# A change to a kernel

A Trainium2 kernel in raw Bass for eight cores. Each change is traced through the code before it is run; then its result is given, and at the end why.

## The inputs

From the reference program:

~~~python
D_MODEL = 1024
BATCH = 4
SEQ = 4096
DEPTH = 1
DN_HEADS = 4
DN_HEAD_K = 128
DN_HEAD_V = 128
DN_CONV = 4
DN_CHUNK = 64
DF_HEADS = 4
DF_HEAD = 64
DF_BLOCK = 128
ROPE_THETA = 500000.0
ROPE_DIM = DF_HEAD // 4
FFN_DIM = 2816
FFN_CONV = 3
EPS = 1e-6
POS_OFFSET_MAX = 1024
DN_QK = DN_HEADS * DN_HEAD_K
DN_V = DN_HEADS * DN_HEAD_V
DF_QK = 2 * DF_HEADS * DF_HEAD
DF_V = DF_HEADS * 2 * DF_HEAD
MIX_WIDTH = DN_V + DF_V
IN_SIZES = (DN_QK, DN_QK, DN_V, DN_V, DN_HEADS, DN_HEADS, DF_QK, DF_QK, DF_V)
IN_WIDTH = sum(IN_SIZES)
IN_SPLITS = tuple(sum(IN_SIZES[:i + 1]) for i in range(len(IN_SIZES) - 1))
def setup_inputs(seed: int = 0) -> dict:
    key = jax.random.key(seed)
    ks = jax.random.split(key, 24)
    f32 = jnp.float32
    L = DEPTH
    def nrm(k, shape, scale):
        return jax.random.normal(k, shape, f32) * scale
    def gain(k, n):
        return 1.0 + 0.02 * jax.random.normal(k, (L, n), f32)
    x = jax.random.normal(ks[0], (BATCH, SEQ, D_MODEL), f32)
    offset = jax.random.randint(ks[1], (BATCH, 1), 0, POS_OFFSET_MAX, dtype=jnp.int32)
    positions = offset + jnp.arange(SEQ, dtype=jnp.int32)[None, :]
    dt = jnp.exp(jax.random.uniform(ks[2], (L, DN_HEADS), f32, math.log(1e-3), math.log(1e-1)))
    dn_dt_bias = dt + jnp.log(-jnp.expm1(-dt))
    dn_a_log = jnp.log(jax.random.uniform(ks[3], (L, DN_HEADS), f32, 1.0, 16.0))
    return {
        'x': x,
        'positions': positions,
        'norm1_w': gain(ks[4], D_MODEL),
        'w_in': nrm(ks[5], (L, D_MODEL, IN_WIDTH), D_MODEL ** -0.5),
        'dn_conv_w': nrm(ks[6], (L, DN_CONV, 2 * DN_QK + DN_V), DN_CONV ** -0.5),
        'dn_a_log': dn_a_log,
        'dn_dt_bias': dn_dt_bias,
        'dn_norm_w': gain(ks[7], DN_HEAD_V),
        'df_q_norm_w': gain(ks[8], DF_HEAD),
        'df_k_norm_w': gain(ks[9], DF_HEAD),
        'df_lambda_q1': nrm(ks[10], (L, DF_HEAD), 0.1),
        'df_lambda_k1': nrm(ks[11], (L, DF_HEAD), 0.1),
        'df_lambda_q2': nrm(ks[12], (L, DF_HEAD), 0.1),
        'df_lambda_k2': nrm(ks[13], (L, DF_HEAD), 0.1),
        'df_subln_w': gain(ks[14], 2 * DF_HEAD),
        'w_out': nrm(ks[15], (L, MIX_WIDTH, D_MODEL), MIX_WIDTH ** -0.5),
        'norm2_w': gain(ks[16], D_MODEL),
        'w_up': nrm(ks[17], (L, D_MODEL, 2 * FFN_DIM), D_MODEL ** -0.5),
        'ffn_conv_w': nrm(ks[18], (L, FFN_CONV, 2 * FFN_DIM), FFN_CONV ** -0.5),
        'ffn_conv_b': nrm(ks[19], (L, 2 * FFN_DIM), 0.02),
        'w_down': nrm(ks[20], (L, FFN_DIM, D_MODEL), FFN_DIM ** -0.5),
    }
~~~

## The kernel

This version passes the check below. Parts that the changes do not touch are left out, as marked.

~~~python
import contextlib
import math
import numpy as np
import ml_dtypes
import concourse.bass as bass
import concourse.mybir as mybir
from concourse.bass_utils import run_bass_kernel_spmd
F32 = mybir.dt.float32
BF16 = mybir.dt.bfloat16
I32 = mybir.dt.int32
F32R = mybir.dt.float32r
ALU = mybir.AluOpType
# ... lines 13 to 15 left out
NB = 32
OB0 = 15
NOB = 17
D = 1024
# ... lines 20 to 24 left out
    def __init__(self, sem, events, step=1):
        self.sem = sem
        self.at = {}
# ... lines 28 to 33 left out
        self.pools = {p: [[0.0, ()] for _ in range(n)] for p, n in pools.items()}
    def step(self, key, engine, ns, rank, after=(), banks=(), table=None, late=100):
        self.steps[key] = (engine, ns, rank, after, banks, table, late)
    def run(self):
        self.order, self.engine, self.bank, self.freed, self.end = {}, {}, {}, {}, {}
        steps = self.steps
        left, follow = {}, {}
        for key, (engine, ns, rank, after, banks, table, late) in steps.items():
# ... lines 42 to 101 left out
def build_program():
# ... lines 103 to 111 left out
    nw_d = din("nw", [2, D], F32)
# ... lines 113 to 119 left out
    P, A, V, G, SP = nc.tensor, nc.scalar, nc.vector, nc.gpsimd, nc.sync
# ... lines 121 to 125 left out
    def sb(stack, name, shape, dt, side=None):
        return stack.enter_context(nc.sbuf_tensor(name, shape, dt, side=side))
    def bufs(stack, name, n, shape, dt):
        return [sb(stack, "%s_%d" % (name, i), shape, dt) for i in range(n)]
# ... lines 130 to 158 left out
    ph = contextlib.ExitStack()
# ... lines 160 to 168 left out
    xnT = sb(ph, "xnT", [128, 8 * 512], BF16)
# ... lines 170 to 182 left out
    MR = bufs(ph, "MR", 3, [128, 1024], F32R)
# ... lines 184 to 211 left out
    mixB = sb(rs_, "mixB", [128, NOB * 512], BF16, side="right")
    at = contextlib.ExitStack()
    qTd = sb(at, "qTd", [128, 4 * 2048], BF16)
    qTh = sb(at, "qTh", [128, 4 * 4], BF16)
    kTd = sb(at, "kTd", [128, 4 * 4096], BF16)
    Vd = sb(at, "Vd", [128, NB * 512], BF16)
# ... lines 218 to 225 stand in the diff
    turn_in = bufs(ph, "turn_in", 2, [128, 512], BF16)
    turn_out = bufs(ph, "turn_out", 2, [128, 512], BF16)
    u1 = sb(ph, "u1", [128, 512], F32)
# ... lines 229 to 232 left out
    df_v = banks(ph, "dfv", 2)
    ph.close()
    ph = contextlib.ExitStack()
# ... lines 236 to 243 stand in the diff
    rms = sb(ph, "rms", [128, 512], F32)
    osqd = sb(ph, "osqd", [128, 512], BF16)
# ... lines 246 to 249 left out
    FT = [(0, 384), (384, 384), (768, 384), (1152, 384), (1536, 384), (1920, 128)]
    NFT = len(FT)
    fh = contextlib.ExitStack()
    HT0 = 16
    HTW = HT0 + 2048
    hnT = sb(fh, "hnT", [128, 8 * HTW], BF16)
# ... lines 256 to 278 stand in the diff
    fh.close()
    def wup(pas, i, w, k):
# ... lines 281 to 308 left out
    plan = Plan({"proj": 2, "core": 6})
# ... lines 310 to 314 left out
        tt = b // 4
        at = b - 6.5
# ... lines 317 to 324 left out
    for tt in TTS:
        at = 4 * tt - 4.8
# ... lines 327 to 372 left out
    for tt in TTS:
        e = end_of_tile(tt)
        old = [(s_, e) for s_ in ("kd", "E1", "E2", "qd", "X", "Su")] if tt >= 2 else []
        at = 4 * tt - 2.9
# ... lines 377 to 381 left out
        tt = c // 4
        k_in = [("mu", tt, cc) for cc in KC]
        q_in = [("mu", tt, cc) for cc in QC]
        at = c - 2.6
# ... lines 386 to 421 left out
        at = c - 0.3
# ... lines 423 to 439 left out
    on = {e: tally("dn_" + e, plan.order[e]) for e in ("pe", "act", "dve", "pool")}
    wdn_in = {w: sem("wdn_in_" + w) for w in "gkvqz"}
    wdn_first = {}
    for tt in TTS:
# ... lines 444 to 448 left out
    def done(*key):
        t = on[plan.engine[key]]
        return t.sem, t.at[key]
# ... lines 452 to 454 left out
    NDF = len(df_items)
    df_last = {tt: n for n, (tt, cc) in enumerate(df_items)}
    df_first = {tt: min(n for n in range(NDF) if df_items[n][0] == tt) for tt in TTS}
    def df_cols(n):
        tt, cc = df_items[n]
        return 510 if tt == 3 and cc < 4 else 0
    def v_blocks(n):
        at = {}
        for tt in TTS:
# ... lines 464 to 467 left out
    NGR = NDF // 4
# ... lines 469 to 483 left out
    turn_put = [sem("turn_put%d" % i) for i in range(2)]
    halo_zero = sem("halo_zero")
    xs_out = sem("xs_out")
# ... lines 487 to 491 left out
    df_pe = tally("df_pe", ev)
    ev = []
    df_walk(lambda n: ev.append(("sqd", n)), lambda n: ev.extend([("ln", n), ("rs", n)]), lambda b: ev.append(("v", b)), lambda g: None)
    df_act = tally("df_act", ev)
# ... lines 496 to 498 left out
    df_dve = tally("df_dve", ev)
# ... lines 500 to 503 left out
        tt, cc = df_items[4 * g]
# ... lines 505 to 510 left out
        tt, cc = df_items[n]
# ... lines 512 to 517 left out
    groups = [None] + [(hp, 512 * gq, 16 + 4 * gq) for hp in range(4) for gq in range(4)]
    NG = len(groups)
    pairs = [(g, kb) for g in range(1, NG) for kb in range(groups[g][2] + 4)]
# ... lines 521 to 526 stand in the diff
        g, kb = pairs[p]
        return max(0, (kb - groups[g][2]) * 128)
    def at_walk(halo_score, score, halo_value, value, den, ms):
# ... lines 530 to 533 left out
        for t in range(NP + 11):
            if t + 3 < NP:
# ... lines 536 to 538 left out
            if 1 <= t <= NP:
# ... lines 540 to 547 left out
    at_pe = tally("at_pe", ev)
    uses = [e for e in ev if e[0] not in ("O", "hO")]
    use_n = {e: n for n, e in enumerate(uses)}
    at_act = tally("at_act", [a for e in uses for a in {"hS": [("hP",)], "S": [("P",) + e[1:]], "den": [("dl",) + e[1:], ("dr",) + e[1:]], "ms": [("ml",) + e[1:], ("mr",) + e[1:]]}[e[0]]])
# ... lines 552 to 566 left out
    at_dve = tally("at_dve", ev)
# ... lines 568 to 587 left out
    w2_in = sem("w2_in")
# ... lines 589 to 591 left out
    hT_in = [sem("hT_in%d" % i) for i in range(2)]
    o_act = tally("o_act", [e for ob in range(NOB + 1) for e in
                            ([(s, ob) for s in ("sq", "ln", "rs")] if ob < NOB else []) + ([("hnT", 0)] if ob == 2 else [])])
    o_dve = tally("o_dve", [e for ob in range(NOB + 1) for e in
# ... lines 596 to 603 left out
        for pas in range(2):
# ... lines 605 to 616 left out
    ff_downs = [(pas, ob) for pas in range(2) for ob in range(16)]
# ... lines 618 to 622 left out
    f_act = tally("f_act", [e for n, p in enumerate(ff_pairs + [None]) for e in
                            ([("ac0",) + p, ("ac1",) + p] if p else []) + ([("sg",) + ff_pairs[n - 1]] if n > 0 else [])])
    ev = []
    for n in range(len(ff_pairs) + 1):
        if n < len(ff_pairs):
            ev += [("c",) + ff_pairs[n] + (j, w) for j in (1, 0) for w in range(2)]
        if n > 0:
            pas, tt, i = ff_pairs[n - 1]
            ev.append(("act", pas, tt, i))
            if i == DEFER - 1 and n > DEFER:
                ev += [("res",) + e + (h,) for e in down_of(*((pas, tt - 1) if tt > 0 else (pas - 1, NFT - 1))) for h in range(2)]
    f_dve = tally("f_dve", ev + [("res",) + e + (h,) for e in down_of(1, NFT - 1) for h in range(2)])
    def last_down(pas, tt):
        return ("dn", pas, FT[tt][0] // 128 + FT[tt][1] // 128 - 1, 1)
# ... lines 637 to 642 stand in the diff
        return proj_ps[plan.bank[key][0]]
    def core_bank(*key, i=0):
        return core_ps[plan.bank[key][i]]
    def pe_bank_free(*key):
        for k in plan.freed[key]:
# ... lines 648 to 742 left out
    def pe_q(c, r):
        L, mr = Lt[c % 3], MR[c % 3]
# ... lines 745 to 836 left out
    PE_STEPS = {"cs": pe_cs, "xT": pe_xT, "gb": pe_gb, "pj": pe_pj, "vT": pe_vT, "nm": pe_nm, "fr": pe_fr, "ro": pe_ro, "kk": pe_kk, "mT": pe_mT, "q": pe_q,
                "r2": pe_r2, "eb": pe_eb, "qk": pe_qk, "W": pe_W, "V": pe_V, "S": pe_S, "O": pe_O, "on": pe_on}
    def pe_dn():
        for kind, *i in plan.order["pe"]:
            PE_STEPS[kind](*i)
    def pe_df_proj(n):
        tt, cc = df_items[n]
# ... lines 844 to 847 left out
            P.wait_ge(wdf_in["k"], 16 * 8)
        if cc == 0 and tt == 3:
# ... lines 850 to 855 stand in the diff
    def pe_df_norm(n):
        a0 = df_cols(n)
# ... lines 858 to 863 stand in the diff
        if b == 0:
# ... lines 865 to 870 stand in the diff
    def pe_df_turn(g):
        a0 = df_a0(g)
# ... lines 873 to 881 stand in the diff
                ins = P.matmul(ps[:, c:c + 4], lhsT=kTd[:, hp * 4096 + kb * 128:hp * 4096 + (kb + 1) * 128], rhs=qTh[:, hp * 4:hp * 4 + 4], start=(c == 0), stop=(c == 252))
        ins.then_inc(at_pe.sem, 1)
    def pe_score(p):
        g, kb = pairs[p]
        hp, q0, kd = groups[g]
        off = pair_off(p)
# ... lines 888 to 893 stand in the diff
        ins.then_inc(at_pe.sem, 1)
    def pe_halo_value():
        P.wait_ge(at_dve.sem, at_dve.at[("hm",)])
        for hp in range(4):
            for kb in range(16):
                ins = P.matmul(pO[:, hp * 4:hp * 4 + 4], lhsT=Vd[:, kb * 512 + hp * 128:kb * 512 + (hp + 1) * 128], rhs=hPT[:, kb * 16 + hp * 4:kb * 16 + hp * 4 + 4], start=(hp == 0 and kb == 0), stop=(hp == 3 and kb == 15))
        ins.then_inc(at_pe.sem, 1)
    def pe_value(p):
        g, kb = pairs[p]
        hp, q0, kd = groups[g]
        off = pair_off(p)
        if kb >= kd:
            P.wait_ge(at_dve.sem, at_dve.at["m", p])
        else:
            P.wait_ge(at_act.sem, at_act.at["P", p])
        if kb == 0:
            P.wait_ge(at_dve.sem, at_dve.at["raw", g - 1])
        for m in range(2):
            ins = P.matmul(pO[:, m * 512 + off:(m + 1) * 512], lhsT=Vd[:, kb * 512 + hp * 128:kb * 512 + (hp + 1) * 128], rhs=PT[p % NPT][:, m * 512 + off:(m + 1) * 512], start=(kb == 0), stop=(kb == kd + 3))
        ins.then_inc(at_pe.sem, 1)
    def pe_den(g):
        ps = slot(("den", g))
        P.wait_ge(at_act.sem, slot_free(("den", g)))
        if g == 0:
            P.wait_ge(at_dve.sem, at_dve.at[("hm",)])
            for kb in range(16):
                ins = P.matmul(ps[:, 0:16], lhsT=pval[:, :], rhs=hPT[:, kb * 16:(kb + 1) * 16], start=(kb == 0), stop=(kb == 15))
        else:
            P.wait_ge(at_dve.sem, at_dve.at["acc", g_last[g]])
# ... lines 923 to 926 left out
        ins.then_inc(at_pe.sem, 1)
    def pe_ms(g):
        n = 8 if g == 0 else 512
        P.wait_ge(at_act.sem, slot_free(("ms", g)))
        P.wait_ge(at_pool.sem, at_pool.at["sq", g])
        P.matmul(slot(("ms", g))[:, 0:n], lhsT=ones128, rhs=osqd[:, 0:n], start=True, stop=True).then_inc(at_pe.sem, 1)
    def pe_wo(ob):
        for half in range(2):
# ... lines 935 to 940 stand in the diff
            ins.then_inc(o_pe.sem, 1)
    def pe_hT():
        P.wait_ge(o_dve.sem, o_dve.at["hn", 0])
        for k in range(8):
            ins = P.transpose(out=wo_pb[0][:, k * 128:k * 128 + 2], in_=hn[0][rows(0), k * 128:(k + 1) * 128], identity=identb[rows(0), rows(0)])
        ins.then_inc(o_pe.sem, 1)
    def pe_ff_up(pas, tt, i):
        t0, N = FT[tt]
# ... lines 949 to 954 stand in the diff
            for w in range(2):
                P.wait_ge(f_dve.sem, f_dve.at[("c",) + ff_pairs[n - 3] + (0, w)])
        for w in range(2):
            ps = up_ps[(2 * n + w) % 6]
            for k in range(8):
                ins = P.matmul(ps[:, 0:N + 2], lhsT=wup(pas, i, w, k), rhs=hnT[:, k * HTW + HT0 - 2 + t0:k * HTW + HT0 + t0 + N], start=(k == 0), stop=(k == 7))
            ins.then_inc(f_pe.sem, 1)
    def pe_ff_down(pas, tt):
# ... lines 963 to 965 left out
        for ob, j in ff_blocks(tt):
            for half in range(2):
                if (pas, ob) != (0, 0):
                    P.wait_ge(f_dve.sem, f_dve.at["res", *ff_downs[ff_dn[pas, ob] - 1], half])
                for i in range(11):
                    ins = P.matmul(dn_ps2[half][:, :], lhsT=actT[(pas * NFT + tt) % 2][i][:, j * 128:(j + 1) * 128], rhs=Wd[:, i * 1024 + half * 512:i * 1024 + (half + 1) * 512], start=(i == 0), stop=(i == 10))
                ins.then_inc(f_pe.sem, 1)
# ... lines 973 to 991 stand in the diff
            A.wait_ge(*done("xT", b - 2))
        if b >= 4:
            A.wait_ge(*done("xn", b - 4))
        signal(A.activation(out=xn[b % 2][:], in_=xt[b % 3][:], func=AF.Square, accum_out=ss[b % 4][:, 0:1]), "sq", b)
    def act_xln(b):
        A.wait_ge(*done("sq", b))
        signal(A.activation(out=ss[b % 4][:, 1:2], in_=ss[b % 4][:, 0:1], func=AF.Ln, bias=EPS, scale=1.0 / D), "xln", b)
    def act_xrs(b):
        A.wait_ge(*done("xln", b))
        signal(A.activation(out=ss[b % 4][:, 2:3], in_=ss[b % 4][:, 1:2], func=AF.Exp, scale=-0.5), "xrs", b)
    def act_xnT(b):
        tt, j = b // 4, b % 4
        A.wait_ge(*done("xT", b))
        if j == 0 and tt > 0:
            A.wait_ge(xs_out, 16 * tt)
            A.wait_ge(*done("gb", tt - 1))
            A.wait_ge(*done("pj", tt - 1, tile_chains(tt - 1)[-1]))
        signal(A.activation(out=xnT3[:, :, j * 128:(j + 1) * 128], in_=as_bf(proj_bank("xT", b)).rearrange("p (k t) -> p k t", k=8), func=AF.Copy), "xnT", b)
# ... lines 1010 to 1012 left out
        signal(A.activation(out=s_[:, 16:32], in_=s_[:, 0:16], func=AF.Exp), "ge1", tt)
# ... lines 1014 to 1016 left out
        signal(A.activation(out=s_[:, 32:48], in_=s_[:, 16:32], func=AF.Ln, bias=1.0), "gsp", tt)
# ... lines 1018 to 1020 left out
        signal(A.activation(out=small[tt % 2][:, 48:64].rearrange("p (j c) -> p j c", c=4), in_=ps3[:, :, 4:8], func=AF.Exp, scale=-1.0), "ge2", tt)
# ... lines 1022 to 1024 left out
        signal(A.activation(out=s_[:, 64:80], in_=s_[:, 48:64], func=AF.Ln, bias=1.0), "gbl", tt)
    def act_gbt(tt):
        A.wait_ge(*done("gbl", tt))
        signal(A.activation(out=bbuf[:, tt * 16:tt * 16 + 16], in_=small[tt % 2][:, 64:80], func=AF.Exp, scale=-1.0), "gbt", tt)
# ... lines 1029 to 1034 left out
        signal(A.activation(out=d3, in_=proj_bank("pj", tt, cc)[:, c0:512].rearrange("p (b t) -> p b t", t=128), func=AF.Silu), "zs", tt, cc)
# ... lines 1036 to 1043 left out
        signal(A.activation(out=stg[n % 3][:, p0 + 3:515], in_=proj_bank("pj", tt, cc)[:, p0:512], func=AF.Copy), "st", tt, cc)
# ... lines 1045 to 1061 left out
        signal(A.activation(out=rsb[m % 3][:, c0:512], in_=proj_bank("nm", tt, cc)[:, c0:512], func=AF.Ln, bias=EPS, scale=1.0), "ln", tt, cc)
# ... lines 1063 to 1082 left out
        signal(A.activation(out=sc[tt % 2][:, 0:64], in_=core_bank("cs", tt)[:, 0:64], func=AF.Exp), "sx", tt)
# ... lines 1084 to 1086 left out
        signal(A.activation(out=sc[tt % 2][:, 80:112], in_=core_bank("cs", tt)[:, 48:80], func=AF.Copy), "sy", tt)
# ... lines 1088 to 1099 left out
    def half(bank, s):
# ... lines 1101 to 1105 left out
        signal(A.activation(out=m_of(c), in_=heads(core_bank("mT", c)[:, :]), func=AF.Copy), "M0", c)
# ... lines 1107 to 1109 left out
        signal(A.activation(out=m_of(c), in_=heads(core_bank("q", c, 0)[:, :]), func=AF.Copy), "me", c)
    def act_ma(c, r):
        A.wait_ge(*done("q", c, r))
        signal(A.activation(out=m_of(c)[:, 0:2, :], in_=half(core_bank("q", c, r), 0), func=AF.Copy), "ma", c, r)
# ... lines 1114 to 1116 left out
        signal(A.activation(out=m_of(c)[:, 2:4, :], in_=half(core_bank("q", c, r, i=1), 0), func=AF.Copy), "mb", c, r)
    def act_le(c, r):
        A.wait_ge(*done("q", c, r))
        signal(A.activation(out=Lt[c % 3][:], in_=core_bank("q", c, r, i=2 if r < 5 else 1)[:, :], func=AF.Copy), "le", c, r)
# ... lines 1121 to 1134 left out
        signal(A.activation(out=vn[c % 2][:], in_=core_bank("V", c)[:, :], func=AF.Copy), "vn", c)
# ... lines 1136 to 1141 left out
        signal(A.activation(out=Sbf[c % 2][:], in_=S32[:], func=AF.Copy), "Sb", c)
# ... lines 1143 to 1146 left out
        signal(A.activation(out=osq[:], in_=core_bank("O", c)[:, :], func=AF.Square), "o2", c)
# ... lines 1148 to 1151 left out
        signal(A.activation(out=rsO[:], in_=core_bank("on", c)[:, :], func=AF.Ln, bias=EPS, scale=1.0), "ol", c)
    def act_or(c):
        A.wait_ge(*done("ol", c))
        signal(A.activation(out=rsO[:], in_=rsO[:], func=AF.Exp, scale=-0.5), "or", c)
# ... lines 1156 to 1164 left out
        A.wait_ge(rp_dve.sem, rp_dve.at["sb"])
        A.activation(out=rtab, in_=rfrac, func=AF.Sin, scale=6.2831).then_inc(rp_act, 1)
    def act_df_proj(n):
        a0 = df_cols(n)
        A.wait_ge(df_pe.sem, df_pe.at["proj", n])
        A.activation(out=sqd[n % 2][:, a0:512], in_=df_ps[n % 4][:, a0:512], func=AF.Square).then_inc(df_act.sem, 1)
    def act_df_norm(n):
        a0 = df_cols(n)
        A.wait_ge(df_pe.sem, df_pe.at["pn", n])
        if n >= 2:
            A.wait_ge(df_dve.sem, df_dve.at["qn", n - 2])
        A.activation(out=rsd[n % 2][:, a0:512], in_=dn_nrm[0][:, a0:512], func=AF.Ln, bias=EPS, scale=1.0).then_inc(df_act.sem, 1)
        A.wait_ge(df_act.sem, df_act.at["ln", n])
        A.activation(out=rsd[n % 2][:, a0:512], in_=rsd[n % 2][:, a0:512], func=AF.Exp, scale=-0.5).then_inc(df_act.sem, 1)
    def act_df_values(b):
        A.wait_ge(df_pe.sem, df_pe.at["v", b])
        A.activation(out=Vd[:, b * 512:(b + 1) * 512], in_=df_v[b % 2][:, :], func=AF.Copy).then_inc(df_act.sem, 1)
    def act_halo():
        A.wait_ge(at_pe.sem, at_pe.at[("hS",)])
        A.activation(out=hPT[:], in_=slot(("hS",))[:, 0:256], func=AF.Exp, scale=0.125).then_inc(at_act.sem, 1)
    def act_exp(p):
        off = pair_off(p)
        A.wait_ge(at_pe.sem, at_pe.at["S", p])
        if p >= NPT:
            A.wait_ge(at_pe.sem, at_pe.at["O", p - NPT])
            A.wait_ge(at_dve.sem, at_dve.at["acc", p - NPT])
        if off == 0:
            A.activation(out=PT[p % NPT][:], in_=slot(("S", p))[:], func=AF.Exp, scale=0.125).then_inc(at_act.sem, 1)
        else:
            A.activation(out=both(PT[p % NPT])[:, :, off:512], in_=both(slot(("S", p)))[:, :, off:512], func=AF.Exp, scale=0.125).then_inc(at_act.sem, 1)
    def act_den(g):
# ... lines 1196 to 1201 stand in the diff
    def act_ms(g):
        n = 8 if g == 0 else 512
        A.wait_ge(at_pe.sem, at_pe.at["ms", g])
        A.activation(out=rms[:, 0:n], in_=slot(("ms", g))[:, 0:n], func=AF.Ln, bias=EPS, scale=1.0).then_inc(at_act.sem, 1)
        A.wait_ge(at_act.sem, at_act.at["ml", g])
        A.activation(out=rms[:, 0:n], in_=rms[:, 0:n], func=AF.Exp, scale=-0.5).then_inc(at_act.sem, 1)
    def act_hn(ob):
        s_ = hss[ob % 3]
        A.wait_ge(o_dve.sem, o_dve.at["res", ob, 1])
        if ob > 0:
            A.wait_ge(o_act.sem, o_act.at["sq", ob - 1])
        if ob >= 3:
            A.wait_ge(o_dve.sem, o_dve.at["hn", ob - 3])
        r = rows(ob)
        A.activation(out=hsq[r, :], in_=hr[ob % 3][r, :], func=AF.Square, accum_out=s_[r, 0:1]).then_inc(o_act.sem, 1)
        A.wait_ge(o_act.sem, o_act.at["sq", ob])
        A.activation(out=s_[r, 1:2], in_=s_[r, 0:1], func=AF.Ln, bias=EPS, scale=1.0 / D).then_inc(o_act.sem, 1)
        A.wait_ge(o_act.sem, o_act.at["ln", ob])
        A.activation(out=s_[r, 2:3], in_=s_[r, 1:2], func=AF.Exp, scale=-0.5).then_inc(o_act.sem, 1)
    def act_hnT():
        A.wait_ge(o_pe.sem, o_pe.at["hT", 0])
        A.activation(out=hnT3[:, :, HT0 - 2:HT0], in_=wo_pb[0][:, :].rearrange("p (k t) -> p k t", k=8)[:, :, 0:2], func=AF.Copy).then_inc(o_act.sem, 1)
    def act_ff_up(pas, tt, i):
        t0, N = FT[tt]
        n = ff_n[pas, tt, i]
        for w in range(2):
# ... lines 1228 to 1230 left out
            if n >= 3:
                old = ff_pairs[n - 3]
                if w == 0:
                    A.wait_ge(f_act.sem, f_act.at[("sg",) + old])
                A.wait_ge(f_dve.sem, f_dve.at[("act",) + old])
            A.activation(out=uacc[n % 3][w][:, 0:N], in_=up_ps[(2 * n + w) % 6][:, 2:N + 2], func=AF.Identity, scale=pp[:, wc + 2:wc + 3], bias=pp[:, 204 + c:205 + c]).then_inc(f_act.sem, 1)
    def act_ff_gate(pas, tt, i):
        n = ff_n[pas, tt, i]
        N = FT[tt][1]
# ... lines 1240 to 1242 left out
        A.activation(out=sgt[n % 2][:, 0:N], in_=uacc[n % 3][0][:, 0:N], func=AF.Silu).then_inc(f_act.sem, 1)
    def act_program():
        A.wait_ge(pp_in, 16)
        A.activation(out=misc[:, 0:4], in_=pp[:, 248:252], func=AF.Exp).then_inc(setup.sem, 1)
# ... lines 1247 to 1269 stand in the diff
        V.wait_ge(*done("xrs", b))
        if b >= 2:
            V.wait_ge(*done("xT", b - 2))
        signal(V.scalar_tensor_tensor(out=xn[b % 2][:], in0=xt[b % 3][:], scalar=ss[b % 4][:, 2:3], in1=w1r[:], op0=ALU.mult, op1=ALU.mult), "xn", b)
# ... lines 1274 to 1280 left out
        signal(V.tensor_tensor(out=small[tt % 2][:, 0:16].rearrange("p (j c) -> p j c", c=4), in0=ps3[:, :, 0:4], in1=pp[:, 252:256].unsqueeze(1).broadcast_to([128, 4, 4]), op=ALU.add), "dt", tt)
    def dve_g(tt):
        V.wait_ge(*done("gsp", tt))
        signal(V.tensor_tensor(out=gbuf[:, tt * 16:tt * 16 + 16].rearrange("p (j c) -> p j c", c=4), in0=small[tt % 2][:, 32:48].rearrange("p (j c) -> p j c", c=4), in1=misc[:, 0:4].unsqueeze(1).broadcast_to([128, 4, 4]), op=ALU.mult), "g", tt)
    def dve_lb(tt):
        V.wait_ge(*done("gbl", tt))
        signal(V.tensor_scalar(out=lbuf[:, tt * 16:tt * 16 + 16], in0=small[tt % 2][:, 64:80], scalar1=-1.0, scalar2=None, op0=ALU.mult), "lb", tt)
    def dve_tap(j, tt, cc):
        n = conv_n[tt, cc]
        c0 = first_col(tt, cc)
        sg, ac = stg[n % 3], acc[n % 6]
# ... lines 1292 to 1310 left out
        signal(V.tensor_tensor(out=d3, in0=as_bf(proj_bank("vT", tt, cc))[:, 0:512].rearrange("p (j t) -> p j t", j=4), in1=each(b4), op=ALU.mult), "vt", tt, cc)
# ... lines 1312 to 1315 left out
        signal(V.tensor_scalar(out=sc[tt % 2][:, 64:80], in0=sc[tt % 2][:, 48:64], scalar1=-1.0, scalar2=None, op0=ALU.mult), "nb", tt)
# ... lines 1317 to 1321 left out
        signal(V.tensor_tensor(out=heads(kdec[c % 3][:]), in0=heads(as_bf(core_bank("fr", c))[:, 0:512]), in1=each(scale(c, "behind", 0, 4)), op=ALU.mult), "kd", c)
# ... lines 1323 to 1439 left out
    def dve_acc(p):
        g, kb = pairs[p]
# ... lines 1442 to 1499 left out
    def dve_ff_up(pas, tt, i):
        n = ff_n[pas, tt, i]
        N = FT[tt][1]
        for j in (1, 0):
            for w in range(2):
# ... lines 1505 to 1509 left out
                V.scalar_tensor_tensor(out=uacc[n % 3][w][:, 0:N], in0=up_ps[(2 * n + w) % 6][:, j:j + N], scalar=pp[:, wc + j:wc + j + 1], in1=uacc[n % 3][w][:, 0:N], op0=ALU.mult, op1=ALU.add).then_inc(f_dve.sem, 1)
    def dve_ff_act(pas, tt, i):
        n = ff_n[pas, tt, i]
        N = FT[tt][1]
        V.wait_ge(f_act.sem, f_act.at["sg", pas, tt, i])
# ... lines 1515 to 1518 left out
        V.tensor_tensor(out=actT[(pas * NFT + tt) % 2][i][:, 0:N], in0=uacc[n % 3][1][:, 0:N], in1=sgt[n % 2][:, 0:N], op=ALU.mult).then_inc(f_dve.sem, 1)
    def dve_ff_down(pas, tt):
        for ob, j in ff_blocks(tt):
            n = ff_dn[pas, ob]
            V.wait_ge(h_in[n % 3], 16 * (n // 3 + 1))
            for half in range(2):
                hf = slice(half * 512, (half + 1) * 512)
                V.wait_ge(f_pe.sem, f_pe.at["dn", pas, ob, half])
                V.tensor_tensor(out=hts[n % 3][:, hf], in0=dn_ps2[half][:, :], in1=hts[n % 3][:, hf], op=ALU.add).then_inc(f_dve.sem, 1)
    def dve_program():
# ... lines 1529 to 1538 left out
        V.wait_ge(setup.sem, setup.at["expl"])
        V.scalar_tensor_tensor(out=misc[:, 4:5], in0=misc[:, 6:7], scalar=-LAM_INIT, in1=misc[:, 5:6], op0=ALU.add, op1=ALU.subtract).then_inc(setup.sem, 1)
        V.wait_ge(const_in, 48)
# ... lines 1542 to 1560 stand in the diff
            if n > 0:
                pas, tt, i = ff_pairs[n - 1]
                dve_ff_act(pas, tt, i)
# ... lines 1564 to 1570 stand in the diff
            G.wait_ge(*done("t3", *convs[n - 3]))
            G.wait_ge(*done("ho", *convs[n - 3]))
        if tt > 0:
# ... lines 1574 to 1590 left out
    def pool_mu(tt, cc):
# ... lines 1592 to 1594 left out
        if tt >= 2:
            G.wait_ge(*done("S", end_of_tile(tt)))
            if own(end_of_tile(tt)):
                G.wait_ge(*done("O", end_of_tile(tt)))
# ... lines 1599 to 1636 left out
    def pool_df_tables(tt):
        if tt == 0:
            G.wait_ge(rope_out, 16)
        if tt >= 2:
            G.wait_ge(df_dve.sem, df_dve.at["add", df_last[tt - 2] // 4])
        for t, tab in enumerate((Stab, Ctab)):
            r0 = t * 64 + tt * 8
            G.dma_start(out=tab[tt % 2][:], in_=rope_d[4 * r0:4 * r0 + 32, :].unsqueeze(0).broadcast_to([4, 32, 512])).then_inc(tab_in[tt % 2], 16)
    def pool_df_x(tt):
        if tt == 0:
            G.wait_ge(xs_out, 16)
        if tt >= 2:
            G.wait_ge(df_pe.sem, max(df_pe.at["proj", df_last[tt - 2]], df_pe.at["v", 4 * (tt - 2) + 3]))
        G.dma_start(out=xs[tt % 2][:], in_=xs_d[tt]).then_inc(xs_in[tt % 2], 16)
    def pool_wup(dst, pair0, n, pas, done):
        for k in range(8):
            for w in range(2):
# ... lines 1654 to 1656 left out
    def pool_wd(pas):
        for i in range(11):
            G.dma_start(out=Wd[:, i * 1024:(i + 1) * 1024], in_=w_down[pas * 1408 + i * 128:pas * 1408 + (i + 1) * 128, :]).then_inc(wd_in, 16)
    def pool_sq(g):
        G.wait_ge(at_dve.sem, at_dve.at["oc", g])
        G.tensor_tensor(out=of_one(osqd, g), in0=of_map(raw, g, 0), in1=of_map(raw, g, 0), op=ALU.mult).then_inc(at_pool.sem, 1)
    def pool_program():
        G.memset(halo[:], 0.0).then_inc(pool_setup, 1)
        G.memset(S32[:], 0.0).then_inc(pool_setup, 1)
        G.memset(Sbf[1][:], 0.0).then_inc(pool_setup, 1)
        for w in "gkv":
# ... lines 1668 to 1693 stand in the diff
            SP.wait_ge(h_out[n % 3], 16 * (n // 3))
        if pas == 1:
            SP.wait_ge(h_out[ff_dn[0, ob] % 3], 16 * (ff_dn[0, ob] // 3 + 1))
        SP.dma_start(out=hts[n % 3][:], in_=out_d[ob * 128:(ob + 1) * 128, :]).then_inc(h_in[n % 3], 16)
    def sp_ff_store(n):
        pas, ob = ff_downs[n]
        SP.wait_ge(f_dve.sem, f_dve.at["res", pas, ob, 1])
        SP.dma_start(out=out_d[ob * 128:(ob + 1) * 128, :], in_=hts[n % 3][:]).then_inc(h_out[n % 3], 16)
    def sp_load(b):
        if b >= 3:
            SP.wait_ge(*done("xn", b - 3))
        SP.dma_start(out=xt[b % 3][:], in_=xl[b * 128:(b + 1) * 128, :]).then_inc(x_in[b % 3], 16)
    def sp_keep(tt):
        SP.wait_ge(*done("xnT", 4 * tt + 3))
        SP.dma_start(out=xs_d[tt], in_=xnT[:]).then_inc(xs_out, 16)
    def sp_hT(ob):
        SP.wait_ge(o_dve.sem, o_dve.at["hn", ob])
        SP.dma_start(out=hnT3[:, :, HT0 + (ob - 1) * 128:HT0 + ob * 128], in_=hn[ob % 2][:], transpose=True).then_inc(hT_in[ob % 2], 16)
    def sp_keep_h(ob):
        SP.wait_ge(o_dve.sem, o_dve.at["res", ob, 1])
        SP.dma_start(out=out_d[(ob - 1) * 128:ob * 128, :], in_=hr[ob % 3][:]).then_inc(hr_out[ob % 3], 16)
    def sp_turn_get(g):
        SP.wait_ge(df_dve.sem, max([df_dve.at["qn", 4 * g + 3]] + ([df_dve.at["add", g - 2]] if g >= 2 else [])))
        for m in range(2):
            SP.dma_start(out=turn_in[g % 2][64 * m:64 * m + 64, df_a0(g):512], in_=df_rows(g, m)).then_inc(turn_get[g % 2], 16)
    def sp_turn_put(g):
        SP.wait_ge(df_dve.sem, df_dve.at["add", g])
        for m in range(2):
            dst = qTh[64 * m:64 * m + 16, :].rearrange("p (h m t) -> p h m t", m=2, t=2)[:, :, m, :] if g == HALO else df_rows(g, m)
            SP.dma_start(out=dst, in_=turn_out[g % 2][64 * m:64 * m + 64, df_a0(g):512]).then_inc(turn_put[g % 2], 16)
    def sp_program():
        sp_load(0)
        SP.dma_start(out=pp[:], in_=pp_d[:, :]).then_inc(pp_in, 16)
        SP.dma_start(out=w1r[:], in_=nw_d[0:1, :].partition_broadcast(128)).then_inc(w1_in, 16)
        SP.dma_start(out=cb[:], in_=cb_d[:, :]).then_inc(const_in, 16)
        sp_load(1)
        sp_load(2)
        SP.dma_start(out=cf[:], in_=cf_d[:, :]).then_inc(const_in, 16)
        SP.dma_start(out=pval[:], in_=pval_d[:, :]).then_inc(const_in, 16)
        SP.dma_start(out=posr, in_=posr_d[:, :]).then_inc(pos_in, 16)
        for kind, *i in plan.order["sp"]:
            if kind == "xl" and i[0] >= 3:
                sp_load(*i)
            elif kind == "xs":
                sp_keep(*i)
            if (kind, *i) == ("xs", 1):
# ... lines 1740 to 1746 stand in the diff
                sp_turn_put(g - 1)
# ... lines 1748 to 1757 stand in the diff
            SP.dma_start(out=xr[ob % 3][rows(ob), :], in_=xl[t0:(OB0 + ob + 1) * 128, :]).then_inc(xr_in[ob % 3], 16)
            if ob >= 3:
                sp_keep_h(ob - 2)
                sp_hT(ob - 2)
# ... lines 1762 to 1773 stand in the diff
            sp_ff_store(n)
            if n + 3 < ND:
# ... lines 1776 to 1782 stand in the diff
    pool_program()
    sp_program()
# ... lines 1785 to 1829 left out
def make_in_maps(inp):
# ... lines 1831 to 1841 left out
    for c in range(8):
        b, half = c // 2, c % 2
# ... lines 1844 to 1858 left out
def kernel(**inputs):
# ... lines 1860 to 1864 left out
    res = run_bass_kernel_spmd(nc, maps, core_ids=list(range(8)))
    out = np.zeros((4, 4096, D), np.float32)
    for c in range(8):
        b, half = c // 2, c % 2
        out[b, half * 2048:(half + 1) * 2048] = res.results[c]["out"]
    return out
~~~

## The check

Each version is built for the chip and then run in the instruction-level simulator with its race detector on. The run must end, and the outputs must be finite and agree with the reference within bounds. A version can fail by a data race, a semaphore race, a deadlock, NaN or inf, wrong values, a read of memory that it has not written, or a refusal by the build. The simulator fills memory that was never written with NaN and refuses most reads of bytes that still belong to an earlier tile.

## Change 1, to the kernel above

~~~diff
--- before.py
+++ after.py
@@ -218,8 +218,7 @@
     ph = contextlib.ExitStack()
     Wdf = wbuf
     xs = [wbuf[:, 12288:16384], sb(ph, "xs_s", [128, 4096], BF16)]
-    Stab = bufs(ph, "Stab", 2, [128, 512], F32)
-    Ctab = bufs(ph, "Ctab", 2, [128, 512], F32)
+    Stab, Ctab = zip(*[(sb(ph, "Stab_%d" % i, [128, 512], F32), sb(ph, "Ctab_%d" % i, [128, 512], F32)) for i in range(2)])
     sqd = bufs(ph, "sqd", 2, [128, 512], BF16)
     rsd = bufs(ph, "rsd", 2, [128, 512], F32)
     qh = sb(ph, "qh", [128, 8], BF16)
@@ -236,8 +235,8 @@
     Wo = sb(rs_, "Wo", [128, 8 * 1024], BF16, side="right")
     NPT = 5
     PT = bufs(ph, "PT", NPT, [128, 1024], BF16)
+    hPT = sb(ph, "hPT", [128, 256], BF16)
     raw = sb(ph, "raw", [128, 1024], F32)
-    hPT = sb(ph, "hPT", [128, 256], BF16)
     PaccP = bufs(ph, "PaP", 2, [128, 1024], BF16)
     PaccO = bufs(ph, "PaO", 2, [128, 1024], BF16)
     rec = sb(ph, "rec", [128, 1024], F32)
@@ -256,23 +255,23 @@
     hnT3 = hnT[:, :].rearrange("p (k t) -> p k t", k=8)
     hts = bufs(fh, "ht", 3, [128, D], F32)
     wup0b = sb(fh, "wup0b", [128, 2 * 2048], BF16)
-    Wd = sb(fh, "Wd", [128, 11 * 1024], BF16)
+    hss = bufs(fh, "hss", 3, [128, 4], F32)
     ph = contextlib.ExitStack()
     w2r = sb(ph, "w2r", [128, D], F32)
     xr = bufs(ph, "xr", 3, [128, D], F32)
     hr = hts
     hsq = sb(ph, "hsq", [128, D], BF16)
     hn = bufs(ph, "hn", 2, [128, D], BF16)
-    hss = bufs(ph, "hss", 3, [128, 4], F32)
     wo_ps = banks(ph, "wops", 6)
     wo_pb = banks(ph, "wopb", 1, BF16)
     ph.close()
+    Wd = sb(fh, "Wd", [128, 11 * 1024], BF16)
+    uacc = [bufs(fh, "uacc%d" % a, 2, [128, 384], F32) for a in range(3)]
+    sgt = bufs(fh, "sg", 2, [128, 384], F32)
+    actT = [bufs(fh, "act%d" % a, 11, [128, 384], BF16) for a in range(2)]
     rs_.close()
     ph = contextlib.ExitStack()
     wup1 = sb(ph, "wup1", [128, 11 * 2048], BF16)
-    uacc = [bufs(ph, "uacc%d" % a, 2, [128, 384], F32) for a in range(3)]
-    sgt = bufs(ph, "sg", 2, [128, 384], F32)
-    actT = [bufs(ph, "act%d" % a, 11, [128, 384], BF16) for a in range(2)]
     up_ps = banks(ph, "upps", 6)
     dn_ps2 = banks(ph, "downps", 2)
     ph.close()
@@ -521,6 +520,7 @@
     NP = len(pairs)
     g_last = {g: n for n, (g, kb) in enumerate(pairs)}
     g_last[0] = -1
+    first_of_7 = min(p for p, (g, kb) in enumerate(pairs) if kb >= 28 or groups[g][1] >= 1536)
     den_step = {g_last[g] + 3: g for g in range(NG)}
     ms_step = {g_last[g] + 11: g for g in range(NG)}
     def pair_off(p):
@@ -637,6 +637,18 @@
     def phase_end(E, n):
         E.drain().then_inc(phase, 1)
         E.wait_ge(phase, 5 * n)
+    def dn_bank_free(i):
+        for k in (plan.pools["proj"][i] if i < 2 else plan.pools["core"][i - 2])[1]:
+            P.wait_ge(*done(*k))
+    def turned(g):
+        return [(turn_put[i], 32 * len([k for k in range(g + 1) if k % 2 == i])) for i in range(2)]
+    LAST_V = ("O", NP - 1)
+    LAST_G = NG - 1
+    def mix_ready(ob):
+        return 0 if ob == 0 else max(g for g in range(1, NG) if groups[g][1] // 512 == (ob - 1) // 4)
+    def hn_blocks(tt):
+        return (FT[tt][0] + FT[tt][1]) // 128
+    LAST_ON = {r: max(ob for ob in range(NOB) if ob % 3 == r) for r in range(3)}
     def hs(h):
         return slice(h * 128, (h + 1) * 128)
     def proj_bank(*key):
@@ -850,6 +862,8 @@
             P.wait_ge(wdf_in["q"], 16 * 8)
         if n >= 4:
             P.wait_ge(df_dve.sem, df_dve.at["qn", n - 4])
+        else:
+            dn_bank_free(n)
         for k in range(8):
             ins = P.matmul(df_ps[n % 4][:, a0:512], lhsT=Wdf[:, k * 1536 + cc * 128:k * 1536 + cc * 128 + 128], rhs=xs[tt % 2][:, k * 512 + a0:(k + 1) * 512], start=(k == 0), stop=(k == 7))
         ins.then_inc(df_pe.sem, 1)
@@ -858,6 +872,8 @@
         P.wait_ge(df_act.sem, df_act.at["sqd", n])
         if n >= 1:
             P.wait_ge(df_act.sem, df_act.at["ln", n - 1])
+        else:
+            dn_bank_free(4)
         P.matmul(dn_nrm[0][:, a0:512], lhsT=blk64, rhs=sqd[n % 2][:, a0:512], start=True, stop=True).then_inc(df_pe.sem, 1)
     def pe_df_values(b):
         tt, j = b // 4, b % 4
@@ -865,6 +881,8 @@
             P.wait_ge(wdf_in["v"], 16 * 8)
         if b >= 2:
             P.wait_ge(df_act.sem, df_act.at["v", b - 2])
+        else:
+            dn_bank_free(6 + b)
         for k in range(8):
             ins = P.matmul(df_v[b % 2][:, :], lhsT=xs[tt % 2][:, k * 512 + j * 128:k * 512 + (j + 1) * 128], rhs=Wdf[:, k * 1536 + 1024:k * 1536 + 1536], start=(k == 0), stop=(k == 7))
         ins.then_inc(df_pe.sem, 1)
@@ -873,9 +891,14 @@
         P.wait_ge(turn_get[g % 2], 32 * (g // 2 + 1))
         if g >= 1:
             P.wait_ge(df_dve.sem, df_dve.at["u1", g - 1])
+        else:
+            dn_bank_free(5)
         P.matmul(df_rot[0][:, a0:512], lhsT=rotT, rhs=turn_in[g % 2][:, a0:512], start=True, stop=True).then_inc(df_pe.sem, 1)
     def pe_halo_score():
         ps = slot(("hS",))
+        for sm, v in turned(df_last[6] // 4):
+            P.wait_ge(sm, v)
+        P.wait_ge(df_dve.sem, df_dve.at["qn", NDF - 1])
         for kb in range(16):
             for hp in range(4):
                 c = kb * 16 + hp * 4
@@ -888,6 +911,13 @@
         ps = slot(("S", p))
         if use_n["S", p] >= 3:
             P.wait_ge(at_act.sem, slot_free(("S", p)))
+        elif p == 0:
+            P.wait_ge(df_dve.sem, df_dve.at["u1", NGR - 1])
+        else:
+            P.wait_ge(df_act.sem, df_act.at["v", NB - 1])
+        if p == first_of_7:
+            for sm, v in turned(NGR - 1):
+                P.wait_ge(sm, v)
         for m in range(2):
             lo, hi = 64 * m, 64 * m + 64
             ins = P.matmul(ps[:, m * 512 + off:(m + 1) * 512], lhsT=kTd[lo:hi, hp * 4096 + kb * 128:hp * 4096 + (kb + 1) * 128], rhs=qTd[lo:hi, hp * 2048 + q0 + off:hp * 2048 + q0 + 512], start=True, stop=True)
@@ -935,6 +965,12 @@
             n = 2 * ob + half
             if n >= 6:
                 P.wait_ge(o_dve.sem, o_dve.at["res", (n - 6) // 2, n % 2])
+            elif n < 2:
+                P.wait_ge(at_dve.sem, at_dve.at["raw", LAST_G])
+            else:
+                P.wait_ge(at_act.sem, at_act.at["mr", LAST_G])
+            if half == 0:
+                P.wait_ge(at_dve.sem, at_dve.at["mix", mix_ready(ob)])
             for m in range(8):
                 mix = mixA if m < 4 else mixB
                 ins = P.matmul(wo_ps[n % 6][rows(ob), :], lhsT=mix[:, (ob * 4 + m % 4) * 128 + (126 if ob == 0 else 0):(ob * 4 + m % 4 + 1) * 128], rhs=Wo[:, m * 1024 + half * 512:m * 1024 + (half + 1) * 512], start=(m == 0), stop=(m == 7))
@@ -949,6 +985,16 @@
         n = ff_n[pas, tt, i]
         if (tt, i) == (0, 0):
             P.wait_ge(wup_in[pas], 16 * 16)
+        if pas == 0 and i == 0:
+            b = hn_blocks(tt)
+            if tt == 0:
+                P.wait_ge(o_act.sem, o_act.at["hnT", 0])
+            for r in range(2):
+                P.wait_ge(hT_in[r], 16 * len([ob for ob in range(1, b + 1) if ob % 2 == r]))
+        if n < 3:
+            for w in range(2):
+                last = max(u for u in range(2 * NOB) if u % 6 == 2 * n + w)
+                P.wait_ge(o_dve.sem, o_dve.at["res", last // 2, last % 2])
         if (pas, tt, i) == (0, 0, 9):
             P.wait_ge(wup0b_in, 16 * 16)
         if n >= 3:
@@ -973,19 +1019,15 @@
     def pe_program():
         P.wait_ge(const_in, 48)
         pe_dn()
-        phase_end(P, 1)
         df_walk(pe_df_proj, pe_df_norm, pe_df_values, pe_df_turn)
-        phase_end(P, 2)
         at_walk(pe_halo_score, pe_score, pe_halo_value, pe_value, pe_den, pe_ms)
-        phase_end(P, 3)
         P.wait_ge(wo_in, 16 * 8)
         for ob in range(NOB):
             pe_wo(ob)
             if ob == 2:
                 pe_hT()
-        phase_end(P, 4)
         ff_walk(pe_ff_up, pe_ff_down)
-        phase_end(P, 5)
+        phase_end(P, 1)
     def act_sq(b):
         A.wait_ge(x_in[b % 3], 16 * (b // 3 + 1))
         if b >= 2:
@@ -1196,6 +1238,9 @@
         A.wait_ge(at_pe.sem, at_pe.at["den", g])
         if g > 0:
             A.wait_ge(at_dve.sem, at_dve.at["o", g - 1])
+        else:
+            for sm, v in turned(NGR - 1):
+                A.wait_ge(sm, v)
         A.activation(out=of_group(rec, g), in_=of_group(slot(("den", g)), g), func=AF.Ln, bias=1e-30, scale=1.0).then_inc(at_act.sem, 1)
         A.wait_ge(at_act.sem, at_act.at["dl", g])
         A.activation(out=of_group(rec, g), in_=of_group(rec, g), func=AF.Exp, scale=-1.0).then_inc(at_act.sem, 1)
@@ -1247,23 +1292,19 @@
         A.wait_ge(setup.sem, setup.at["s2"])
         A.activation(out=misc[:, 5:7], in_=misc[:, 5:7], func=AF.Exp).then_inc(setup.sem, 1)
         act_dn()
-        phase_end(A, 1)
         df_walk(act_df_proj, act_df_norm, act_df_values, lambda g: None)
-        phase_end(A, 2)
         at_walk(act_halo, act_exp, lambda: None, lambda p: None, act_den, act_ms)
-        phase_end(A, 3)
         for ob in range(NOB + 1):
             if ob < NOB:
                 act_hn(ob)
             if ob == 2:
                 act_hnT()
-        phase_end(A, 4)
         act_ff_up(*ff_pairs[0])
         for n in range(1, len(ff_pairs)):
             act_ff_up(*ff_pairs[n])
             act_ff_gate(*ff_pairs[n - 1])
         act_ff_gate(*ff_pairs[-1])
-        phase_end(A, 5)
+        phase_end(A, 1)
     def dve_xn(b):
         if b == 0:
             V.wait_ge(w1_in, 16)
@@ -1542,19 +1583,15 @@
         V.tensor_copy(out=onesr[:], in_=ones128).then_inc(setup.sem, 1)
         V.tensor_scalar(out=misc[:, 7:8], in0=pp[:, 67:68], scalar1=1.0 - LAM_INIT, scalar2=None, op0=ALU.mult).then_inc(setup.sem, 1)
         dve_dn()
-        phase_end(V, 1)
         df_walk(lambda n: None, dve_df_norm, lambda b: None, dve_df_turn)
-        phase_end(V, 2)
         V.wait_ge(setup.sem, setup.at["subln"])
         dve_at_walk(dve_halo_mask, dve_acc, dve_raw, dve_o, dve_close)
-        phase_end(V, 3)
         V.wait_ge(w2_in, 16)
         dve_res(0)
         for ob in range(1, NOB):
             dve_res(ob)
             dve_hn(ob - 1)
         dve_hn(NOB - 1)
-        phase_end(V, 4)
         for n in range(len(ff_pairs) + 1):
             if n < len(ff_pairs):
                 dve_ff_up(*ff_pairs[n])
@@ -1564,7 +1601,7 @@
                 if i == DEFER - 1 and n > DEFER:
                     dve_ff_down(*((pas, tt - 1) if tt > 0 else (pas - 1, NFT - 1)))
         dve_ff_down(1, NFT - 1)
-        phase_end(V, 5)
+        phase_end(V, 1)
     def pool_hi(tt, cc):
         n = conv_n[tt, cc]
         if n >= 3:
@@ -1668,26 +1705,28 @@
             for k in range(8):
                 pool_wdn(w, k)
         pool_dn()
-        phase_end(G, 1)
         G.memset(qTh[:], 0.0).then_inc(halo_zero, 1)
         pool_df_tables(0)
         for tt in TTS[1:]:
             pool_df_x(tt)
             pool_df_tables(tt)
-        phase_end(G, 2)
+        G.wait_ge(df_pe.sem, max(df_pe.at["v", NB - 1], df_pe.at["proj", NDF - 1]))
         for k in range(8):
             G.dma_start(out=Wo[:, k * 1024:(k + 1) * 1024], in_=w_out[k * 128:(k + 1) * 128, :]).then_inc(wo_in, 16)
         pool_wup(wbuf, 0, 9, 0, wup_in[0])
         for g in range(NG):
             pool_sq(g)
-        phase_end(G, 3)
+        G.wait_ge(o_dve.sem, o_dve.at["res", NOB - 8, 1])
         pool_wup(wup0b, 9, 2, 0, wup0b_in)
+        for ob in range(NOB - 3, NOB):
+            G.wait_ge(o_dve.sem, o_dve.at["hn", ob])
+        for r in range(2):
+            G.wait_ge(hT_in[r], 16 * 8)
         pool_wd(0)
-        phase_end(G, 4)
         pool_wup(wup1, 0, 11, 1, wup_in[1])
         G.wait_ge(f_pe.sem, f_pe.at[last_down(0, NFT - 1)])
         pool_wd(1)
-        phase_end(G, 5)
+        phase_end(G, 1)
     def sp_ff_load(n):
         pas, ob = ff_downs[n]
         if n >= 3:
@@ -1740,7 +1779,6 @@
                 SP.wait_ge(rp_act, 1)
                 SP.dma_start(out=rope_d[:, :].rearrange("(r h) t -> r h t", h=4), in_=rtab.unsqueeze(1).broadcast_to([128, 4, 512])).then_inc(rope_out, 16)
         SP.wait_ge(xs_out, 16 * 8)
-        phase_end(SP, 1)
         for g in range(NGR):
             sp_turn_get(g)
             if g >= 1:
@@ -1748,10 +1786,10 @@
         sp_turn_put(NGR - 1)
         for i in range(2):
             SP.wait_ge(turn_put[i], 32 * len([g for g in range(NGR) if g % 2 == i]))
-        phase_end(SP, 2)
-        phase_end(SP, 3)
-        SP.dma_start(out=w2r[:], in_=nw_d[1:2, :].partition_broadcast(128)).then_inc(w2_in, 16)
+        SP.wait_ge(at_pe.sem, at_pe.at[LAST_V])
         for ob in OBS:
+            if ob == 2:
+                SP.dma_start(out=w2r[:], in_=nw_d[1:2, :].partition_broadcast(128)).then_inc(w2_in, 16)
             if ob >= 3:
                 SP.wait_ge(o_dve.sem, o_dve.at["res", ob - 3, 1])
             t0 = OB0 * 128 + 126 if ob == 0 else (OB0 + ob) * 128
@@ -1762,12 +1800,9 @@
         for ob in (NOB - 2, NOB - 1):
             sp_keep_h(ob)
             sp_hT(ob)
-        for r in range(2):
-            SP.wait_ge(hT_in[r], 16 * 8)
-        phase_end(SP, 4)
+        ND = len(ff_downs)
         for r in range(3):
             SP.wait_ge(hr_out[r], 16 * len([ob for ob in range(1, NOB) if ob % 3 == r]))
-        ND = len(ff_downs)
         for n in range(3):
             sp_ff_load(n)
         for n in range(ND):
@@ -1776,7 +1811,7 @@
                 sp_ff_load(n + 3)
         for r in range(3):
             SP.wait_ge(h_out[r], 16 * len([n for n in range(ND) if n % 3 == r]))
-        phase_end(SP, 5)
+        phase_end(SP, 1)
     pe_program()
     act_program()
     dve_program()
~~~

### Trace

1. The hunks in order:
   - `Stab`/`Ctab` are interleaved.
   - `hPT` moves before `raw`.
   - `hss`, `Wd`, `uacc`, `sgt` and `actT` move into `fh`, with `Wd` after the O-phase `ph.close()`.
   - `first_of_7`, `dn_bank_free`, `turned`, `mix_ready`, `hn_blocks` and other helpers are new; `LAST_ON` is not used in the printed lines.
   - PE gains waits at its first projection, norm, value, turn, halo score, score, output and up matmuls.
   - `act_den` waits on `turned`.
   - The barriers between phases go on all five queues; only the final `phase_end(…, 1)` stays.
   - Pool and SP gain direct waits, and the `w2r` load moves to `ob == 2`.

2. Differential PSUM against the earlier phase. `dn_bank_free(i)` indexes proj banks 0-1 and core banks 2-7. The calls are n = 0..3 for `df_ps`, 4 for `dn_nrm`, 5 for `df_rot`, 6 and 7 for `df_v`. Every first write is gated, if the bank arrays are allocated in that order; those lines are left out.

3. DRAM `xs_d`. The barrier used to follow `SP.wait_ge(xs_out, 16 * 8)`, yet `pool_df_x` waits only `xs_out` 16 at tt 0. Can tt = 7 read unwritten rows? Its wait needs the projections of tile 5. PE has by then executed `pe_df_turn(0)`, which waits `turn_get`, and SP starts `sp_turn_get(0)` only after `xs_out` 128. For lower tiles, `act_xnT` at tile 7 waits `xs_out` 112, and Pool's own dn work on tile 7 comes behind that. Ordered by these waits.

4. Earlier phase to differential phase in SBUF. Pool now runs `G.memset(qTh[:], 0.0)`, the table loads and `pool_df_x(1)` straight after `pool_dn()`. The last of these has no wait of its own for tt = 1. Counted from the base of `at`: `qTh` is at 16384, `xs_s` at 81952-90144, tables up to 98336. Whether a dn buffer at those offsets is still read by PE, ACT or DVE when Pool's dn list ends depends on left-out allocations and plan steps. It stays open as a risk.

5. Attention layout against differential layout, in bytes from `ph`.
   - Old: `xs_s` 0-8192, `Stab_0` -10240, `Ctab_0` -12288, `Stab_1` -14336, `Ctab_1` -16384, `sqd` -18432, `rsd` -22528, `qh`, then `turn_in`, `turn_out`, `u1` from about 22544.
   - New: `PT` 0-10240, `hPT` -10752, `raw` -14848, `PaccP` -18944, `PaccO` -23040, `rec` -27136, `rms` -29184, `osqd` -30208.
   - `PT[0..3]` lie on `xs_s`. `act_exp` waits `at_pe` S; the Trainium skill's TensorE page says matmuls complete in program order, so all projection reads are over.
   - `PT[4]` is `Stab_0` and `hPT` lies in `Ctab_0`, last read for tile 6. `pe_halo_score` waits `turned(df_last[6] // 4)`, and each put follows that group's `add`.

6. `raw` and `PaccP` cover tile 7's tables. The writers, `dve_raw` and `dve_acc` first, and the table reader `dve_df_turn` are all on the Vector queue, reader first, which the skill's PSUM page calls strict FIFO. The order comes from waits: `act_den(0)` waits `turned(NGR-1)`, and Vector's writes over these tables come behind its wait for a later `at_act` count. `rec` covers `turn_out`, which DMAs read: `act_den(0)` waits `turned(NGR-1)`. That closes the cross-queue case.

7. `turned` values. Items are 32 K and 20 Q columns, so NDF = 52 and NGR = 13. Tile 6 ends at group 10: even put 32·6 = 192, odd 32·5 = 160. At group 12: 224 and 192. Could group 12's increments satisfy the wait meant for group 10? Group 12 reuses `turn_out[0]`, whose read by put 10 must finish first; that wait is in left-out DVE lines. Given it, no mixing.

8. Score operands. The first `qd`/`kd` use of tile 7 is gq = 3 (q0 = 1536, kb >= 28). Pairs before it: 20 + 24 + 28 = 72, so `first_of_7` is 72 and waits `turned(12)`. Earlier pairs stop at kb 27 and q 1535, tile 6. Unrotated rows are covered by `qn` of NDF-1.

9. Attention PSUM. The wait pattern fits `pO` in banks 0-1 and slots in 2-3, 4-5, 6-7. The halo score waits the last `qn` (banks 2-3, and bank 4 through `ln`); p = 0 waits the last `u1` (bank 5); p = 1 waits the last `v` (banks 6-7). The halo value follows `hm`, behind the halo score. All three slots are freed first.

10. Pool's `Wo` and `wbuf` loads wait both the last `v` and the last `proj`, so `Wdf` and `xs[0]` are no longer read. Is `Wo` over live `u1`/`turn_out`? `wup1` must end at base+150368 under about 208 KiB, so base is at most 62624. The differential buffers then end near 175 KiB·10³ at most, while `mixA`, `mixB` and `Wo` on the right leave 212992 − 51200 = 161792, so this bound alone does not decide it. No overlap is likely, under that stack layout.

11. Output phase from the `fh` base: `hnT` 0-33024, `hts` -45312, `wup0b` -53504, `hss` about -53600, then `w2r`, `xr`, `hsq`, `hn` (22528 bytes) to 76128. `w2r` and `xr` lie on `Vd` (49184-81952). SP waits `at_pe` of the last O, the last reader of `Vd`. `hr` and `hnT` are written after PE `wo`, behind all scores. `w2_in` is raised at ob 2 with no dependence before it on DVE work behind `V.wait_ge(w2_in, 16)`, so that wait cannot cycle.

12. Output PSUM: n = 0, 1 wait the last `raw` (`pO`), n = 2..5 the last `mr`, after every slot read by ACT. `mix_ready(1)` gives the hp 3 group 13 for gq 0, so all heads are in. `wo_pb` in bank 6 is written at ob 2, after the same `mr` wait.

13. FFN. `Wd` lies exactly on `w2r`, `xr`, `hsq`, `hn`: Pool waits `hn` 14-16 and both `hT_in` at 128 (8 blocks of each parity). PE waits the `hnT` halo and the needed blocks: tt 0 takes 3, values 32 and 16. Up bank 0's last user is u = 30, `res` (15, 0), as waited. `uacc` and `actT` lie on old attention buffers, whose readers are behind PE's waits. `wup1` reaches `Wo` and `mixB` only after the last `hn`.

14. `hts` reload: does ACT or DVE still read `hr`? `sp_hT(16)` waited `hn` 16, which follows all squares and scalings, and `hr_out` waits cover the stores. The growth in the end of `wup1` is only the small `hss`.

15. Every printed barrier removal has a replacement wait or a transitive chain. The riskiest new access that closes is `hPT`/`rec` over tables and `turn_out`, closed by the `turned` waits. The remaining doubt is step 4, an unguarded Pool write over hidden dn buffers, which would be a data race. The forecast is a pass with that reservation.

Verdict before the run: it passes the check (chance of passing: 63 in 100).

### Result

The version failed with a data race.

~~~text
RaceCondition: Single-core race (core 0)
WRITE(kTd) without proper synchronization with prior op READ(xnT) that updates xs_out to 128, but this WRITE only waited on xs_out >= 112. The prior op is SDMA packets on HWDGE queue of SP (qSPDynamicHW) engines 0,1,2,3,4,5,6,7,8,9,10,11,12,13,14,15 (#46 on engine 0).
Prior Instruction I-29621 :  SP DMACopy out=[dt.bfloat16@xs_set+3670016:[[4096, 128], [1, 4096]]] in=[dt.bfloat16@xnT_set:[[4096, 128], [1, 4096]]] queue=qSPDynamicHW mode=Copy oob_is_err=True cce_op=AluOpType.bypass single_packet=False ant_dge_precooked=True  update:S[xs_out]+=16
Current Instruction I-24735 : DVE TensorScalarPtr out=[dt.bfloat16@kTd_set+12288:[[16384, 128], [1, 512]]] in=[dt.float32@dfps_3_set:[[512, 128], [1, 512]], dt.float32@pp_s_set+66:[[512, 128], [1, 1]], dt.float32@rsd_1_set:[[512, 128], [1, 512]]] op0=AluOpType.mult reverse0=False op1=AluOpType.mult reverse1=False apply_transpose=False is_tensor_scalar_addr=False is_scalar_tensor_tensor=True is_tensor_tensor_scan=False negate_second_output=False  update:S[df_dve]++1
~~~

## Trying a fix

The message sets a Vector write of kTd against `sp_keep(7)`: 3670016 = 7·128·4096, so the DMA reads tile 7's `xnT` and raises `xs_out` to 128. The write goes to kTd+12288 = 3·4096 from `df_ps[3]`: item n = 3, head pair 3, tile 0. Its 112 comes from `act_xnT` at tile 7, which waits `16 * tt`. Only SP waits 128; removing `phase_end(SP, 1)` and its partners dropped that order for the other queues. Step 3 followed `xs_d`, not the source. A repair must order the last store before differential writes. One PE wait after `pe_dn()` covers Vector's and ACT's writes alike, since each depends on a projection; this includes `Vd`, which the 8192 bytes of `xnT` may also reach. The later SP stores have waits: `turned`, `hT_in`, `hr_out`.

~~~diff
--- before.py
+++ after.py
@@ -1020,4 +1020,5 @@
         P.wait_ge(const_in, 48)
         pe_dn()
+        P.wait_ge(xs_out, 16 * 8)
         df_walk(pe_df_proj, pe_df_norm, pe_df_values, pe_df_turn)
         at_walk(pe_halo_score, pe_score, pe_halo_value, pe_value, pe_den, pe_ms)
~~~

PE signals no projection until `xs_out` is 128, and item 3's square, norm and write all follow from one. The store needs only the ACT copy `xnT` 31, which does not depend on the differential phase, so no cycle appears. No space or count changes. The Pool memset and first table loads probably ran before the reported write. Hidden dn buffers, or later overlaps that the run never reached, remain the risk; a pass is likelier than not. Chance of passing: 77 in 100.

The patched version passed the check.

The pass confirms the order of events: one PE wait for 128 closes the reported race and opens no deadlock; it was not run on a chip. It cures the fault with slightly more order than needed, since the first projections no longer overlap store 7. "item n = 3, head pair 3, tile 0" and Vector's dependence on a projection rest on left-out lines. `pool_df_x(1)` still has no wait of its own.

## Why change 1 failed

The rule that decides: a compute engine may overwrite a buffer that a DMA reads only when the engine is ordered behind the DMA's completion, here by its full completion count, directly or through another queue. Before the change `phase_end(SP, 1)`, standing behind SP's wait for 128, passed that count on to the other queues through its partners.

On a chip nothing orders the pair either: the Trainium skill's DMA page leaves only the full completion count as ordering. Lost data would need store 7 to outlast all remaining delta-rule work and the first projections, which no run shows.

The trace in hindsight. Step 3 is where it went wrong. It treated `xs_out` as guarding DRAM only ("can tt = 7 read unwritten rows?") and never asked who may overwrite the store's SBUF source. It cited 112 for the loads of the lower tiles and 128 only for SP's `sp_turn_get(0)`. The message does not contradict its answer about DRAM rows; the missing question was which count DVE holds before its first `kTd` write.

The printed lines raise that question: `sp_keep` reads `xnT`, every other printed wait on `xs_out` in the failing version stops at 112 or less, and the diff deletes `phase_end(SP, 1)` right after the wait for 128. `xnT` belongs to the earlier stack, whose space `kTd` could reuse; the exact offsets are not printed.

Step 4 looked for hidden readers on PE, ACT and DVE and for a Pool writer, so it missed an SP DMA as reader. The Pool accesses that it suspected, the `qTh` memset, the first table loads and `pool_df_x(1)`, have no printed 128 wait in the patched version either, and it passes. Step 1 lists `Wd` among the buffers that move into `fh`, but it stood there before and only moves behind `ph.close()`. Step 10's "175 KiB·10³" is malformed. Step 15's claim that every removed barrier has a replacement is false, and so is its statement that step 4 holds the only remaining doubt.

To carry over. When a barrier goes, take each DMA whose completion the issuing queue alone waits for, and check that every engine later writing the bytes of its SBUF source is ordered behind the count that includes that DMA's full completion, here 128 and not 112.
